# A change to a kernel

A Trainium2 kernel in Tile. Each change is traced through the code before it is run; then its result is given, and at the end why.

## The inputs

From the reference program:

~~~python
D_MODEL = 1024
BATCH = 1
SEQ = 1024
DEPTH = 2
GRID_W = 64
CTX_LEN = 256
N_MIXERS = 3
EPS = 1e-6
S5_GROUP = 16
S5_GROUPS = D_MODEL // S5_GROUP
S5_STATE = 64
ML_HEADS = 4
ML_HEAD_DIM = D_MODEL // ML_HEADS
ML_CHUNK = 64
ML_CONV = 3
NA_HEADS = 16
NA_HEAD_DIM = D_MODEL // NA_HEADS
NA_WIN_ROWS = 8
NA_WIN_COLS = 16
ROPE_BASE = 10000.0
D_FF = 128 * ((8 * D_MODEL // 3 + 127) // 128)
FFN_CONV = 3
F32 = jnp.float32
kernel_name = 'hybrid_s5_mlstm_natten_flow_block'
_drawn_inputs = setup_inputs
def setup_inputs(seed: int = 0) -> dict:
    key = jax.random.key(seed)
    ks = iter(jax.random.split(key, 40))
    def nrm(shape, std):
        return std * jax.random.normal(next(ks), shape, F32)
    D, F = D_MODEL, D_FF
    G, P, GC = S5_GROUPS, S5_STATE, S5_GROUP
    H = ML_HEADS
    n_a = len(range(0, DEPTH, N_MIXERS))
    n_b = len(range(1, DEPTH, N_MIXERS))
    n_c = len(range(2, DEPTH, N_MIXERS))
    inp = {}
    inp['x'] = nrm((BATCH, SEQ, D), 1.0)
    inp['c'] = nrm((BATCH, D), 1.0)
    inp['ctx'] = nrm((BATCH, CTX_LEN, D), 1.0)
    inp['c_ctx'] = nrm((D,), 1.0)
    inp['ada_w'] = nrm((DEPTH, D, 6 * D), 0.5 * D ** -0.5)
    inp['ada_b'] = nrm((DEPTH, 6 * D), 0.02)
    inp['norm1_g'] = 1.0 + nrm((DEPTH, D), 0.02)
    inp['norm2_g'] = 1.0 + nrm((DEPTH, D), 0.02)
    inp['ffn_w_in'] = nrm((DEPTH, D, 2 * F), D ** -0.5)
    inp['ffn_conv'] = nrm((DEPTH, FFN_CONV, 2 * F), FFN_CONV ** -0.5)
    inp['ffn_w_out'] = nrm((DEPTH, F, D), F ** -0.5)
    inp['s5_lam_re'] = -0.5 + nrm((n_a, 2, G, P), 0.01)
    inp['s5_lam_im'] = math.pi * jnp.arange(P, dtype=F32) + nrm((n_a, 2, G, P), 0.01)
    inp['s5_log_dt'] = jax.random.uniform(next(ks), (n_a, 2, G), F32, math.log(1e-3), math.log(1e-1))
    inp['s5_b_re'] = nrm((n_a, 2, G, P, GC), (2 * GC) ** -0.5)
    inp['s5_b_im'] = nrm((n_a, 2, G, P, GC), (2 * GC) ** -0.5)
    inp['s5_c_re'] = nrm((n_a, 2, G, GC, P), 0.5)
    inp['s5_c_im'] = nrm((n_a, 2, G, GC, P), 0.5)
    inp['s5_d'] = nrm((n_a, D), 0.5)
    inp['s5_glu_w'] = nrm((n_a, D, 2 * D), D ** -0.5)
    inp['s5_glu_b'] = nrm((n_a, 2 * D), 0.02)
    inp['ml_w_in'] = nrm((n_b, D, 4 * D), D ** -0.5)
    inp['ml_conv'] = nrm((n_b, ML_CONV, 2 * D), ML_CONV ** -0.5)
    inp['ml_w_if'] = nrm((n_b, 2, D, 2 * H), 0.1 * D ** -0.5)
    inp['ml_b_if'] = jnp.concatenate(
        [nrm((n_b, 2, H), 0.1), jnp.linspace(3.0, 6.0, H, dtype=F32) + nrm((n_b, 2, H), 0.1)], axis=-1)
    inp['ml_norm_g'] = 1.0 + nrm((n_b, D), 0.02)
    inp['ml_w_out'] = nrm((n_b, D, D), D ** -0.5)
    inp['na_w_qkv'] = nrm((n_c, D, 3 * D), D ** -0.5)
    inp['na_rpb'] = nrm((n_c, NA_HEADS, 2 * NA_WIN_ROWS - 1, 2 * NA_WIN_COLS - 1), 0.1)
    inp['na_w_out'] = nrm((n_c, D, D), D ** -0.5)
    inp['final_g'] = 1.0 + nrm((D,), 0.02)
    return inp
def setup_inputs(seed=0):
    import zlib
    import numpy as np
    out = dict(_drawn_inputs(seed))
    spreads = {}
    factors = {'ctx': 3.217,
     'norm1_g': 8.0,
     'norm2_g': 6.474,
     's5_lam_re': 64.0,
     's5_glu_b': 8.0,
     'ml_w_if': 8.0,
     'ml_norm_g': 64.0,
     'final_g': 8.22,
     'c_ctx': 3.256,
     'ml_conv': 4.027}
    for name, (base, spread) in spreads.items():
        noise = np.random.default_rng([zlib.crc32(name.encode()), seed]).standard_normal(out[name].shape)
        drawn = base * np.exp(spread * noise) if base else spread * noise
        out[name] = jnp.asarray(drawn.astype(out[name].dtype))
    for name, factor in factors.items():
        out[name] = (out[name] * factor).astype(out[name].dtype)
    return out
~~~

## The kernel

This version passes the check below. Parts that the changes do not touch are left out, as marked.

~~~python
import math
from contextlib import ExitStack, nullcontext
import numpy as np
import concourse.bass as bass
import concourse.tile as tile
from concourse import mybir
from concourse._compat import with_exitstack
import concourse._compat as _compat
def _warn_once_fixed(msg, *args, **kwargs):
    kwargs.pop("level", None)
_compat.warn_once_per_call_stack = _warn_once_fixed
_compat.log.warn_once_per_call_stack = _warn_once_fixed
# ... lines 13 to 25 left out
KT = 8
SEQ = 1024
CTX = 256
# ... lines 29 to 32 left out
NG, GC, NP = 64, 16, 64
L = 8
NCH = 160
NCC = 32
NH, DH = 4, 256
def raw(ap, off, dims):
    return bass.AP(tensor=ap.tensor, offset=ap.offset + off, ap=[list(ap.ap[0])] + [list(d) for d in dims])
# ... lines 40 to 50 left out
def constants():
    p = np.arange(128)
    ident = np.eye(128)
# ... lines 54 to 57 left out
    return np.ascontiguousarray(np.concatenate([ident, sel, mask8, mask16, sel32], axis=1).astype(np.float32))
# ... lines 59 to 72 left out
    e.row = {}
# ... lines 74 to 76 left out
        e.row[name] = r
        r += n
    assert r == 128
    e.ident = kc[:, 0:128]
# ... lines 81 to 93 left out
def prelude_params(e, psum, pool, ins):
# ... lines 95 to 97 left out
    ps = psum.tile([128, 512], F32, name="ps", tag="tr", bufs=3)
# ... lines 99 to 103 left out
    rb = pool.tile([128, 128], F32, name="rowsb", tag="rowsb")
    nc.scalar.dma_start(rb[:96], flat_rows(ins["ada_b"]))
    ps = psum.tile([128, 512], F32, name="ps", tag="tr", bufs=3)
    nc.tensor.transpose(ps[:, :96], rb[:96], e.ident[:96, :96])
    nc.vector.tensor_copy(e.adab, ps[:, :96])
def prelude_conv(e, psum, pool, ins):
    nc = e.nc
    fc = flat_rows(ins["ffn_conv"])
    for i, n in ((0, 128), (128, 128), (256, 8)):
        rb = pool.tile([128, 128], F32, name="rowsb", tag="rowsb")
        nc.sync.dma_start(rb[:n], fc[i:i + n])
        ps = psum.tile([128, 512], F32, name="ps", tag="tr", bufs=3)
# ... lines 116 to 191 left out
class Norm:
# ... lines 193 to 199 left out
        self.sq = f"nsq{e.norms % 2}"
    def square(self, k):
# ... lines 202 to 205 left out
        else:
            sq = self.pool.tile([128, n], F32, name="nsq", tag=self.sq)
# ... lines 208 to 210 left out
    def columns(self):
# ... lines 212 to 215 left out
        self.ps = self.psum.tile([128, 512], F32, name="nps", tag=self.tag)
        ss = self.ps[:, 508:512]
        for j, a in enumerate(self.at):
            nc.tensor.matmul(ss[:, j:j + 1], lhsT=self.acc[:, a:a + 128], rhs=e.ones[:, 0:1], start=j == 0, stop=True,
                             skip_group_check=True)
# ... lines 221 to 225 left out
    def modulate(self, hi, lo, layer, which):
        e, nc, c0, n = self.e, self.e.nc, self.c0, self.n
        r = self.columns()
        rb = self.ps
        for j, a in enumerate(self.at):
            nc.tensor.transpose(rb[:, a:a + 128], r[:, j:j + 1].to_broadcast([128, 128]), e.ident)
        sg = segs(c0, n)
# ... lines 233 to 245 left out
def load_split(e, pool, w, m, bufs=3, rb=2):
    nc = e.nc
    r = pool.tile([128, KT, 128], F32, name="wraw", tag="wraw", bufs=rb)
    nc.sync.dma_start(r, w[:, m * 128:(m + 1) * 128].rearrange("(k p) m -> p k m", p=128))
    wh = pool.tile([128, KT, 128], F32R, name="wh", tag="wh", bufs=bufs)
    wl = pool.tile([128, KT, 128], F32R, name="wl", tag="wl", bufs=bufs)
    split(nc, wh, wl, r)
    return wh, wl
def mm3(nc, outs, wh, wl, rhs, kt=KT, outer=False):
# ... lines 255 to 261 left out
def glu(e, ins, x, yscr, wp, pu, po, between):
# ... lines 263 to 265 left out
    with ExitStack() as ctx:
        tp = ctx.enter_context(tc.tile_pool(name="gt", bufs=2, reuse_waits="tile"))
# ... lines 268 to 280 left out
        for t in range(10):
            src = cin[t * 128:(t + 1) * 128] if t < 2 else xin[(t - 2) * 128:(t - 1) * 128]
# ... lines 283 to 286 left out
                pt = po.tile([128, 4, 128], F32, name="pt", tag="o")
# ... lines 288 to 291 left out
        for zz, (c0, c1) in zip(z, GLU_PARTS):
            n = c1 - c0
            for m in range(KT):
                us = []
                for half in (1, 0):
                    wh, wl = load_split(e, wp, w, m + 8 * half)
# ... lines 298 to 315 left out
def ffn(e, ins, x, layer, passes, groups, npool, wp, pu, po, H, norm, order, all_in=None, done=None):
    nc, tc = e.nc, e.tc
    w_in, w_out = ins["ffn_w_in"][layer], ins["ffn_w_out"][layer]
# ... lines 319 to 321 left out
    with ExitStack() as ctx:
        pools = {n: ctx.enter_context(tc.tile_pool(name="f" + n, bufs={"t": 1}.get(n, 2), reuse_waits="tile")) for n in order}
        gp, tp, vp = (pools[n] for n in "gtv")
        def in_group(ip, m0, gsz, first):
# ... lines 326 to 329 left out
            for mi in range(gsz):
                mms = (m0 + mi, m0 + mi + FT)
                ws = [load_split(e, wp, w_in, mm) for mm in mms]
# ... lines 333 to 371 left out
                        wr = vp.tile([128, gmax, 128], F32, name="vraw", tag="vraw", bufs=4)
# ... lines 373 to 504 left out
    def tile(self, shape, dt, name, tag=None):
        if (tag or name) not in self.d:
            self.d[tag or name] = self.take(*shape[1:])
        t = self.d[tag or name][:shape[0]]
        return t if dt is F32 else t.bitcast(dt)
PIECE = 8
TRI = ((0, 3), (3, 3), (6, 2))
def s5(e, ctx, ins, yscr, rp):
# ... lines 513 to 516 left out
    dram = ctx.enter_context(tc.tile_pool(name="s5d", bufs=1, space=DRAM))
    lag = dram.tile([NG, 16, 15, 16], F32, name="lag")
    ps = ctx.enter_context(tc.tile_pool(name="s5p", bufs=2, space=PSUM, reuse_waits="tile"))
# ... lines 520 to 528 left out
    X = xp.tile([128, 8 * NCH * 2 * 8], F32, name="X")
# ... lines 530 to 553 left out
            pt = ps.tile([128, 4, 2, NG], F32, name="pt", tag="tr", bufs=3)
# ... lines 555 to 570 left out
    pt = ps.tile([128, 512], F32, name="pt", tag="tr", bufs=3)
# ... lines 572 to 581 left out
    S = sp.take(8, NG)
# ... lines 583 to 594 left out
    t0, t1, rd, qr, qi, nr = S[:, 3], S[:, 4], S[:, 5], S[:, 6], S[:, 7], S[:, 1]
# ... lines 596 to 631 left out
    for h0 in range(0, 16, 4):
        pt = ps.tile([128, 4, 2, NG], F32, name="pt", tag="tr", bufs=3)
        for h in range(4):
            nc.tensor.transpose(pt[:, h].rearrange("p r g -> p (r g)"), raw(braw, h0 + h, [[16, 128]]), e.ident)
        nc.scalar.copy(Bn[:, :, :, h0:h0 + 4].rearrange("p r g h -> p h r g"), pt)
    C = load_c(Cf, craw)
    nc.sync.dma_start(sel32, ins["kc"][:, N_CONST:])
# ... lines 639 to 646 left out
    for i in range(2):
        sq = junk[i].rearrange("p (j f) -> p j f", f=128)
        nc.scalar.activation(sq, xc_raw[:, i], AF.Square)
        nc.vector.tensor_reduce(ssc[:, i], sq, op=OP.add, axis=mybir.AxisListType.X)
    nc.gpsimd.tensor_add(ssc[:, 0], ssc[:, 0], ssc[:, 1])
    pt = ps.tile([128, 512], F32, name="pt", tag="tr", bufs=3)
# ... lines 653 to 655 left out
    for i in range(2):
        nc.gpsimd.tensor_mul(xxs[i].rearrange("p (g j h) -> p j g h", g=8, h=16), xc_raw[:, i].rearrange("p j (g h) -> p j g h", h=16),
                       R[:, 1].unsqueeze(2).unsqueeze(3).to_broadcast([128, 8, 8, 16]))
    def regroup(j, eng):
        o = xs[:, :, 16 * j:16 * j + 16]
        i = uf[:, 1024 * j:1024 * j + 1024].rearrange("p (g h) -> p g h", h=16)
        if eng is nc.scalar:
            nc.scalar.activation(o, i, AF.Copy, scale=R[:, 0, j:j + 1])
# ... lines 664 to 676 left out
    ada_group(e, ps, ins["ada_w"], 0, 0, adaw_next, adas, 256, True)
    ada_gain(e, 0, 0, True)
    for s in range(2):
        for i, vec in enumerate((e.gain[:, 0, 0, s], e.mod[:, 0, 0, :, s])):
            nc.vector.tensor_mul(mx[:, 2 * i + s], vec.unsqueeze(2).to_broadcast([128, 8, 8]),
                                 e.mask8.unsqueeze(1).to_broadcast([128, 8, 8]))
    pt = ps.tile([128, 512], F32, name="pt", tag="v", bufs=3)
    nc.tensor.matmul(pt[:, :256], lhsT=e.sel, rhs=mx.rearrange("p a k g -> p (a k g)"), start=True, stop=True)
    nc.vector.tensor_copy(usc, pt[:, :256].rearrange("p (a s g) -> p a s g", a=2, s=2))
    def u_ctx(i):
        for h in range(2):
            pt = ps.tile([128, 4, 4, NCC], F32, name="pt", tag="tr", bufs=3)
            for g in range(4):
                nc.tensor.transpose(pt[:, g].rearrange("p a c -> p (a c)"), xxs[i][:, (4 * h + g) * 128:(4 * h + g + 1) * 128], e.ident)
            for g in range(4):
                o = raw(u, (32 * i + 4 * h + g) * NCH, [[8 * NCH, 4], [1, NCC]])
                sc, sh = (raw(usc, (a * 2 + 1) * NG + 32 * i + 4 * h + g, [[8, 4], [0, NCC]]) for a in range(2))
                nc.vector.tensor_mul(o, pt[:, g], sc)
                nc.gpsimd.tensor_add(o, o, sh)
    def u_piece(q):
        for h in range(2):
            pt = ps.tile([128, 4, 128], F32, name="ut", tag="tr", bufs=3)
            for g in range(4):
                gg = q * 8 + 4 * h + g
                nc.tensor.transpose(pt[:, g], xs[:, gg], e.ident)
            for g in range(4):
                gg = q * 8 + 4 * h + g
                sc, sh = (usc[:, a, 0, gg:gg + 1] for a in range(2))
                if (gg * KN['ud'] + KN['uo']) % 8 < KN['ud']:
                    nc.vector.tensor_scalar(u[:, gg, NCC:], pt[:, g], sc, sh, op0=OP.mult, op1=OP.add)
                else:
                    nc.scalar.activation(u[:, gg, NCC:], pt[:, g], AF.Identity, scale=sc, bias=sh)
# ... lines 709 to 712 left out
    nc.gpsimd.tensor_mul(dbc, dbc, e.mask16.unsqueeze(1).to_broadcast([128, 16, 16]))
    nc.gpsimd.memset(cb, 0.0)
    def ba_half(i, eng, tmp):
        ba = bap.tile([128, 4, 2, 128], F32, name="ba")
        with tc.issue_after(last.ins) if eng is nc.gpsimd else nullcontext():
            cmul_table(nc, eng, tmp, ba, QB[:, :, :, 4 * i:4 * i + 4], Bn[:, :, 4 * i:4 * i + 4], 4, False)
        return ba
    def ba_transpose(i, ba, t):
        for g in range(0, 4, 2):
            pt = ps.tile([128, 2, 2, 128], F32, name="pt", tag="tr", bufs=3)
            for a in range(2):
                for r in range(2):
                    nc.tensor.transpose(pt[:, a, r], ba[:, g + a, r], e.ident)
            nc.scalar.copy(t[:, 4 * (i % 2) + g:4 * (i % 2) + g + 2], pt)
    def lag_piece(i, bas):
# ... lines 728 to 732 left out
        for a, ba in enumerate(bas):
            for r in range(2):
                for g in range(4):
                    nc.tensor.matmul(pk[32 * g:32 * g + 32, a], lhsT=cb[:, 4 * a + g, r], rhs=ba[:, g, r],
                                     start=r == 0, stop=r == 1, skip_group_check=True)
        nc.scalar.copy(KT, pk[:, 0:2])
        for a in range(2):
            nc.tensor.transpose(pk[:, 2 + a], KT[:, a], e.ident)
        dirs = e.ident.rearrange("p (g d o) -> p d g o", d=2, o=16)
        k0 = pk[32 * q:32 * q + 16, 0]
        for a in range(2):
            for w, d in ((112, 0), (0, 1)):
                nc.tensor.matmul(k0[:, 64 * a:64 * a + 64], lhsT=KT[:, a, w:w + 16], rhs=dirs[:, d], start=d == 0, stop=d == 1,
                                 skip_group_check=True)
# ... lines 747 to 756 left out
    def v_piece(i, t, split):
        nc.gpsimd.memset(X5[:, i, 0], 0.0)
        for a, n in TRI:
            pv = [ps.tile([128, 3, NCH], F32, name="pv", tag="v", bufs=3) for _ in range(2)]
            for r in range(2):
                for g in range(n):
# ... lines 763 to 768 left out
                    for c0, c1 in ((0, NCC), (NCC, NCH)):
                        nc.tensor.matmul(pv[r][b, g, c0:c1], lhsT=w[:, b], rhs=raw(u, gg * NCH + c1 - 1, [[-1, c1 - c0]]),
# ... lines 771 to 776 left out
                for c0, c1, p0 in ((0, NCC, NCC), (NCC + 1, NCH, NCH - 1)):
                    dst = raw(X[b], i * 2560 + p0 * 16 + r * 8 + a, [[1, n], [-16, c1 - c0]])
                    copy_on(nc.vector, nc, dst, pv[r][b, :n, c0:c1])
# ... lines 780 to 782 left out
    for i in range(8):
# ... lines 784 to 792 left out
        if i == 4:
            for r in range(2):
                nc.scalar.copy(QC[f, r], P[f, r, 1:9])
                nc.scalar.copy(QC[b, r], raw(P[b, r], 8 * NG, [[-NG, 8], [1, NG]]))
                nc.scalar.copy(A2[:, 0, r], P[:, 0, 8])
            nc.scalar.activation(A2[:, 1, 0], P[:, 1, 8], AF.Copy, scale=-1.0)
# ... lines 799 to 821 left out
    def toeplitz(i):
        n = 8
        T = tp_.tile([128, n, 128], F32, name="T")
        for j in range(8):
            src = lag[i * n:(i + 1) * n].rearrange("g h l o -> h g (l o)")[:, :, (7 - j) * 16:(15 - j) * 16]
            nc.sync.dma_start(T[16 * j:16 * j + 16], src)
        for g0, m in TRI:
            pt = ps.tile([128, 3, NCH], F32, name="pt2", tag="v", bufs=3)
            for g in range(m):
                nc.tensor.matmul(pt[:, g], lhsT=T[:, g0 + g], rhs=u[:, i * n + g0 + g], start=True, stop=True)
# ... lines 832 to 836 left out
    prelude_conv(e, ps, rp, ins)
# ... lines 838 to 840 left out
    def reverse(eng, p0, q0):
        A = raw(X[b], p0 * 16, [[2560, 8], [1, 64]])
        B = raw(X[b], q0 * 16, [[2560, 8], [-16, 4], [1, 16]])
# ... lines 844 to 849 left out
    with tc.manual_schedule(engines={nc.scalar.engine}):
        for s in range(1, NCH - 1):
            nc.vector.tensor_mul(tb2, A1, raw(X, s * 16 + 8, [[-8, 2], [2560, 8], [1, 8]]))
# ... lines 853 to 855 left out
            if s in parts:
                ada_group(e, ps, ins["ada_w"], *parts[s], lambda: late.tile([128, 4, 256], F32, name="adaw"), sw, 256)
# ... lines 858 to 868 left out
    for i in range(8):
        for a, n in TRI:
            g0 = i * PIECE + a
            py = ps.tile([128, 3, NCH], F32, name="py", tag="tr", bufs=3)
# ... lines 873 to 878 left out
        for j in range(8):
            dst = yscr[i * 128:(i + 1) * 128].rearrange("(g o) i c -> i o g c", o=16)[j]
            nc.sync.dma_start(dst, u[16 * j:16 * j + 16, i * PIECE:(i + 1) * PIECE])
NTOK = CTX + SEQ
CH = 256
NEG = -1e30
def ml_constants():
    nf = 64
    inv = 10000.0 ** (-np.arange(nf) / nf)
    inv = inv.astype(np.float32)
    out = []
    for n in (16, 64):
        ang = (np.arange(n, dtype=np.float32)[None, :] * inv[:, None]).astype(np.float32)
        c, s = np.cos(ang.astype(np.float64)), np.sin(ang.astype(np.float64))
        out += [np.concatenate([c, c]), np.concatenate([s, -s])]
# ... lines 894 to 900 stand in the diff
    nc = e.nc
    w_if, b_if = ins["ml_w_if"][0], ins["ml_b_if"][0]
    wr = wp.tile([128, KT, 128], F32, name="gwr", tag="wraw", bufs=2)[:, 0:2, :64].rearrange("p d (k g) -> p d k g", g=8)
    wz = wp.tile([128, KT, 128], F32, name="gwz", tag="wraw", bufs=2)
    nc.gpsimd.memset(wz, 0.0)
    bias = wp.tile([128, 1], F32, name="gb", tag="wb", bufs=1)
    nc.vector.memset(bias, 0.0)
    for d in range(2):
        nc.sync.dma_start(wr[:, d], w_if[d].rearrange("(k p) g -> p k g", p=128))
        for j in range(2):
            o = 64 * d + 32 * j
            nc.vector.tensor_copy(wz[:, :, o:o + 4], wr[:, d, :, 4 * j:4 * j + 4])
            nc.sync.dma_start(bias[o:o + 4], b_if[d, 4 * j:4 * j + 4].rearrange("(g o) -> g o", o=1))
    gh = wp.tile([128, KT, 128], F32R, name="gwh", tag="wh")
    gl = wp.tile([128, KT, 128], F32R, name="gwl", tag="wl")
    split(nc, gh, gl, wz)
    return gh, gl, bias
def mlstm(e, ins, x, xpool, npool, wpool, left, H, T, hpool):
    nc, tc = e.nc, e.tc
    w_in, w_out = ins["ml_w_in"][0], ins["ml_w_out"][0]
    c0r = e.row["ml_conv"]
    ctx = e.mctx
    dram = ctx.enter_context(tc.tile_pool(name="mld", bufs=1, space=DRAM))
    xd = dram.tile([128, KT, SEQ], F32, name="xd")
    qd = dram.tile([NH, 128, 2, SEQ], F32, name="qd")
    kd = dram.tile([NH, 128, 2, NTOK], F32, name="kd")
    vd = dram.tile([NH, 128, 10, DH], F32, name="vd")
    od = dram.tile([NH, 128, 2, SEQ], F32, name="od")
    zd = dram.tile([NH, 128, 2, SEQ], F32, name="zd")
    rowd = dram.tile([2, NH, 2, SEQ], F32, name="rowd")
    decd = dram.tile([2, NH, 8], F32, name="decd")
    pctx = ExitStack()
    ps = pctx.enter_context(tc.tile_pool(name="mps", bufs=4, space=PSUM, reuse_waits="tile"))
    tp = hpool.enter_context(tc.tile_pool(name="mt", bufs=2, side="right", reuse_waits="tile"))
    hp2 = hpool.enter_context(tc.tile_pool(name="h2", bufs=1, side="right", reuse_waits="tile"))
    T += [hp2.tile([128, 10 * 258], F32R, name=f"g{i}") for i in range(2)]
    def blocks(with_ctx):
        return ([[0]] if with_ctx else []) + [[1, 2], [3, 4]]
    def project(wh, wl, ps_, halo):
        nb = len(ps_)
        u = ps.tile([128, 2, 512], F32, name="u", tag="u", bufs=2)
        mm3(nc, [u[:, i, :256 + 2 * halo] for i in range(nb)], wh, wl,
            lambda k, i, part: H[ps_[i]](part, k)[:, 1 - halo:257 + halo])
        return u
# ... lines 945 to 951 stand in the diff
            wl = wp.tile([128, 4, DH], F32R, name="wl", tag="wl", bufs=3)
            split(nc, wh, wl, r)
            ws.append((wh, wl))
        def products(p):
            u = ps.tile([128, 2, 2, DH], F32, name="u", tag="u", bufs=2)
            for i, b in enumerate(p):
                for t in range(2):
                    for k in range(KT):
                        w = ws[k // 4]
                        for j, (hp, wq) in enumerate(((0, 0), (1, 0), (0, 1))):
                            nc.tensor.matmul(u[:, i, t], lhsT=H[b](hp, k)[:, 1 + 128 * t:129 + 128 * t],
# ... lines 963 to 968 left out
    ga = ap.tile([128, NTOK], F32, name="ga")
    gh, gl, bias = gate_weights(e, ins, wpool)
    value_products = values(0, wpool)
    def early(b):
        u = project(gh, gl, [b], 0)
        nc.scalar.activation(ga[:, b * 256:(b + 1) * 256], u[:, 0, :256], AF.Identity, bias=bias)
        value_products([b])
    early(0)
    early(1)
    for b in left:
        Norm(e, npool, ps, x, ML_BLOCKS[b][0] - 1, 258, "m", nc.vector if b == left[-1] else None).modulate(
            lambda k: H[b](0, k), lambda k: H[b](1, k), 1, 0)
    for k in range(KT):
        nc.sync.dma_start(xd[:, k], x[:, k, LAT0:LAT0 + SEQ])
    for b in (2, 3, 4):
        early(b)
    xpool.close()
# ... lines 986 to 992 stand in the diff
    def gate_rows():
        gctx = ExitStack()
        gp = gctx.enter_context(tc.tile_pool(name="mg", bufs=1, reuse_waits="tile"))
        lf = gp.tile([128, NTOK], F32, name="lf")
        nc.scalar.activation(lf, ga, AF.Abs)
        nc.scalar.activation(lf, lf, AF.Exp, scale=-1.0)
        nc.scalar.activation(lf, lf, AF.Ln, bias=1.0)
        nc.vector.scalar_tensor_tensor(lf, ga, 0.0, lf, op0=OP.min, op1=OP.subtract)
        gi = gp.tile([64, NTOK], F32, name="gi")
        gf = gp.tile([64, NTOK], F32, name="gf")
        nc.gpsimd.memset(gi, 0.0)
        nc.gpsimd.memset(gf, 0.0)
        def turned(ap, a, n):
            return raw(ap, a + n - 1, [[-1, n]])
        for dst, src, o in ((gi, ga, 0), (gf, lf, 32)):
# ... lines 1008 to 1015 stand in the diff
        nc.gpsimd.memset(rst[:, 1].rearrange("p (c n) -> p c n", n=CH)[:, :, 0:1], NEG)
        b = gp.tile([64, NTOK], F32, name="b")
        g = gp.tile([64, NTOK], F32, name="g")
        M = gp.tile([64, NTOK], F32, name="M")
        nc.vector.tensor_tensor_scan(b, rst[:, 0], gf, 0.0, op0=OP.mult, op1=OP.add)
        nc.vector.tensor_sub(g, gi, b)
        nc.vector.tensor_tensor_scan(M, rst[:, 1], g, 0.0, op0=OP.add, op1=OP.max)
        mp = gp.tile([64, 8], F32, name="mp")
        me = gp.tile([64, 8], F32, name="me")
        nc.vector.memset(mp, 0.0)
        nc.vector.memset(me, 0.0)
        for c in range(5):
            z = (c + 1) * CH - 1
            nc.vector.tensor_max(me[:, c:c + 1], mp[:, c:c + 1], M[:, z:z + 1])
            nc.vector.tensor_add(mp[:, c + 1:c + 2], me[:, c:c + 1], b[:, z:z + 1])
        def ch(t):
            return t.rearrange("p (c n) -> p c n", n=CH)
        def bc(t):
            return t[:, 0:5].unsqueeze(2).to_broadcast([64, 5, CH])
        nc.vector.tensor_max(ch(M), ch(M), bc(mp))
        nc.vector.tensor_add(b, b, M)
# ... lines 1037 to 1053 stand in the diff
        nc.scalar.activation(de, de, AF.Exp)
        for d in range(2):
# ... lines 1056 to 1074 stand in the diff
            part = "qkvo".index(kind)
            if kind == "v":
                products = values(h, wp)
                for p in blocks(True):
                    products(p)
# ... lines 1080 to 1086 stand in the diff
                    lat = t0 >= CTX
                    u = project(wh, wl, p, 1 if kind in "qk" else 0)
                    s = tp.tile([128, 2, 256], F32, name="s", tag="s")
                    sv = s[:, :nb]
                    if kind == "o":
                        nc.scalar.activation(sv, u[:, :nb, :256], AF.Tanh, scale=0.5)
                        nc.vector.tensor_scalar(sv, sv, 0.5, 0.5, op0=OP.mult, op1=OP.add)
                        nc.sync.dma_start(od[h, :, j, t0 - CTX:t0 - CTX + n], sv.rearrange("p b n -> p (b n)"))
                        continue
                    cw = [e.par[:, c0r + 16 * a + m:c0r + 16 * a + m + 1] for a in range(3)]
                    nc.scalar.activation(sv, u[:, :nb, 1:257], AF.Copy, scale=cw[1])
                    nc.vector.scalar_tensor_tensor(sv, u[:, :nb, 0:256], cw[0], sv, op0=OP.mult, op1=OP.add)
# ... lines 1099 to 1101 left out
                    nc.scalar.activation(tv, sv, AF.Tanh, scale=0.5)
                    nc.vector.scalar_tensor_tensor(sv, tv, 1.0, sv, op0=OP.add, op1=OP.mult)
                    if not lat:
# ... lines 1105 to 1110 left out
                    r0 = (t0 - CTX) // 64
                    def table(i, sl=slice(0, 128)):
                        t = mc[sl, b0 + i * nt:b0 + (i + 1) * nt]
                        sh = [sl.stop - sl.start, 8, 64]
                        return t[:, r0:r0 + 8].unsqueeze(2).to_broadcast(sh) if j == 0 else t.unsqueeze(1).to_broadcast(sh)
# ... lines 1116 to 1122 left out
                    dst = qd[h, :, j, t0 - CTX:t0 - CTX + n] if kind == "q" else kd[h, :, j, t0:t0 + n]
                    nc.sync.dma_start(dst, s.rearrange("p b n -> p (b n)"))
    ng = e.row["ml_norm_g"]
    def head(h):
        q = hd.tile([128, 2, SEQ], F32, name="q", tag="q")
        k = hd.tile([128, 2, NTOK], F32, name="k", tag="k")
        v = hd.tile([128, 10, DH + 1], F32, name="v", tag="v")
        nc.sync.dma_start(k, kd[h])
        nc.gpsimd.memset(v[:, :, DH:], 1.0)
        nc.sync.dma_start(v[:, :, :DH], vd[h])
        nc.sync.dma_start(q, qd[h])
        hs = hd.tile([128, 8, DH], F32, name="hs", tag="hs")
        sk = hd.tile([128, 4, 3, 128], F32, name="sk", tag="sk")
        C = [None, None]
        KW = {}
        def weighted(t, dirs):
            pk = ps.tile([128, 2, 128], F32, name="pk", tag="m")
# ... lines 1140 to 1146 stand in the diff
                else:
                    nc.vector.tensor_scalar(w, pk.rearrange("p a b -> p (a b)"), sc, None, op0=OP.mult)
                KW[t, d] = w
        def update(d, ci, tiles):
            kw = []
            for t in tiles:
                if (t, d) not in KW:
                    weighted(t, [d] if t in (2, 3, 8, 9) else [d, 1 - d])
                kw.append(KW.pop((t, d)))
            new = hw.tile([128, 2, DH + 1], F32, name="C", tag=f"C{d}")
            for a in range(2):
                pc = ps.tile([128, 512], F32, name="pc", tag="m")
                for i, t in enumerate(tiles):
                    nc.tensor.matmul(pc[:, :DH + 1], lhsT=kw[i][:, a * 128:(a + 1) * 128], rhs=v[:, t],
                                     start=i == 0, stop=i == 1)
                if C[d] is None:
                    nc.scalar.copy(new[:, a], pc[:, :DH + 1])
                else:
                    nc.vector.scalar_tensor_tensor(new[:, a], C[d][:, a], dec[:, d, h, ci:ci + 1], pc[:, :DH + 1],
                                                   op0=OP.mult, op1=OP.add)
            C[d] = new
        def scores(j):
            S = ps.tile([128, 2, CH], F32, name="S", tag="m")
            for a in range(2):
                for kk in range(2):
                    nc.tensor.matmul(S[:, a], lhsT=k[:, kk, CTX + j * CH + a * 128:CTX + j * CH + (a + 1) * 128],
                                     rhs=q[:, kk, j * CH:(j + 1) * CH], start=kk == 0, stop=kk == 1)
            return S
# ... lines 1175 to 1191 stand in the diff
            if first:
                S = scores(j)
                S4 = S.rearrange("p a (b n) -> p (a b) n", n=128)
                nc.scalar.copy(sk[:, j, 0:2], raw(S, 0, [[CH + 128, 2], [1, 128]]))
                nc.scalar.copy(sk[:, j, 2], S4[:, 2 * to + so])
                nc.vector.tensor_mul(dw[:, 0:2], dw[:, 0:2], raw(S, 0, [[CH + 128, 2], [1, 128]]))
                nc.vector.tensor_mul(dw[:, 2], dw[:, 2], S4[:, 2 * so + to])
            else:
                nc.vector.tensor_mul(dw, dw, sk[:, j])
            dn = hw.tile([128, 2], F32, name="dn", tag="dn")
            po = []
            for b in range(2):
                o = ps.tile([128, 512], F32, name="po", tag="m")
                ov = o[:, :DH + 1]
                src = [(dw[:, b], v[:, 2 + 2 * j + b])]
                if b == to:
                    src.append((dw[:, 2], v[:, 2 + 2 * j + so]))
                for i, (w, vv) in enumerate(src):
                    nc.tensor.matmul(ov, lhsT=w, rhs=vv, start=i == 0, stop=False)
                for a in range(2):
                    nc.tensor.matmul(ov, lhsT=qs[:, a, b * 128:(b + 1) * 128], rhs=C[d][:, a], start=False, stop=a == 1)
                nc.scalar.activation(dn[:, b:b + 1], o[:, DH:DH + 1], AF.Abs)
                po.append(o)
            nc.vector.tensor_max(dn, dn, flo[:, 2 * j:2 * j + 2, d, h])
            nc.vector.reciprocal(dn, dn)
            for b in range(2):
                o, hv, rd = po[b][:, :DH], hs[:, 2 * j + b], dn[:, b:b + 1]
                if first:
                    nc.scalar.activation(hv, o, AF.Copy, scale=rd)
                else:
                    nc.vector.scalar_tensor_tensor(hv, o, rd, hv, op0=OP.mult, op1=OP.add)
        for d in range(2):
            update(d, 0, (0, 1))
        for st in range(4):
            for d, j in ((0, st), (1, 3 - st)):
                outputs(d, j, st < 2)
                if st < 3:
# ... lines 1229 to 1235 stand in the diff
        new_rsqrt(e, nc.vector, hw, rs, ss, 8, "hr")
        o = hd.tile([128, 2, SEQ], F32, name="o", tag="q")
        nc.sync.dma_start(o, od[h])
        for t in range(8):
            nc.scalar.activation(hs[:, t], hs[:, t], AF.Copy, scale=rs[:, t:t + 1])
        for a in range(2):
            g = e.par[:, ng + 2 * h + a:ng + 2 * h + a + 1]
            for t0 in (0, 4):
                pt = ps.tile([128, 4, 128], F32, name="pt", tag="m")
                for t in range(4):
                    nc.tensor.transpose(pt[:, t], hs[:, t0 + t, a * 128:(a + 1) * 128], e.ident)
                ov = o[:, a, t0 * 128:(t0 + 4) * 128]
# ... lines 1248 to 1252 left out
    hd = hps.enter_context(tc.tile_pool(name="mhd", bufs=1, reuse_waits="tile"))
    hw = hps.enter_context(tc.tile_pool(name="mhw", bufs=2, reuse_waits="tile"))
    for h in range(NH):
        in_proj(h, "kvqo" if h else "kq")
        if h < NH - 1:
# ... lines 1258 to 1264 left out
    wp = octx.enter_context(tc.tile_pool(name="mow", bufs=2, side="right", reuse_waits="tile"))
# ... lines 1266 to 1268 left out
    def split_out(h, src, at):
        zt = [(zp2 if at else zp).tile([128, 2, SEQ], F32R, name=f"z{p}", tag=f"z{p}{at}") for p in "hl"]
        split(nc, *zt, src)
        return zt
    def weights_out(pool, h0, n, m, tags, bufs, w=128):
        r = pool.tile([128, n, w], F32, name="vraw", tag=tags[0], bufs=bufs)
        nc.sync.dma_start(r, w_out[DH * h0:DH * h0 + 128 * n, m * 128:m * 128 + w].rearrange("(k p) m -> p k m", p=128))
        wh = pool.tile([128, n, w], F32R, name="vh", tag=tags[1], bufs=bufs)
        wl = pool.tile([128, n, w], F32R, name="vl", tag=tags[2], bufs=bufs)
        split(nc, wh, wl, r)
        return wh, wl
    def project_out(z, weights, c0, widths, pool, tag):
        for m in range(KT):
            wh, wl = weights(m)
            a = c0
            for w in widths:
                u = pool.tile([128, 512], F32, name="ou", tag=tag, bufs=2)
                mm3(nc, [u[:, :w]], wh, wl, lambda k, _, part: z[k // 2][part][:, k % 2, a:a + w], kt=2 * len(z))
# ... lines 1287 to 1289 left out
    z3 = head(NH - 1)
    nc.gpsimd.memset(x2[:, :, LAT0 - 1:LAT0], 0.0)
    nc.gpsimd.memset(x2[:, :, LAT0 + SEQ:], 0.0)
    for k in range(KT):
        nc.sync.dma_start(x2[:, k, LAT0:LAT0 + SEQ], xd[:, k])
    z = []
    for h in range(NH - 1):
        zr = zp2.tile([128, 2, SEQ], F32, name="zr", tag="zr")
        nc.sync.dma_start(zr, zd[h])
        z.append(split_out(h, zr, h))
    project_out(z, lambda m: weights_out(wp, 0, 6, m, ("vraw", "vh", "vl"), 2), 0, (512, 512), ps, "u")
# ... lines 1301 to 1303 left out
    w3 = [weights_out(wp3, NH - 1, 2, 4 * q, (f"r{q}", f"h{q}", f"l{q}"), 1, 512) for q in range(2)]
    def last_weights(m):
        return [t[:, :, m % 4 * 128:(m % 4 + 1) * 128] for t in w3[m // 4]]
    z = [split_out(NH - 1, z3, 0)]
# ... lines 1308 to 1315 left out
class Final:
    def __init__(self, e, ctx, ins, out, npool):
# ... lines 1318 to 1321 left out
        fg = ins["final_g"]
        nc.sync.dma_start(self.g, bass.AP(tensor=fg.tensor, offset=fg.offset, ap=[[0, 128], [1, D]]))
    def block(self, x, b, psum):
# ... lines 1325 to 1327 left out
        for t in range(2):
            ot = self.pool.tile([128, D], F32, name="ot")
            for h in range(2):
                pt = psum.tile([128, 512], F32, name="pt", tag="o")
                for k in range(4):
                    nc.tensor.transpose(pt[:, k * 128:(k + 1) * 128], x[:, 4 * h + k, c0 + t * 128:c0 + (t + 1) * 128], e.ident)
                hs = slice(h * 512, (h + 1) * 512)
                nc.vector.scalar_tensor_tensor(ot[:, hs], pt, r[:, t:t + 1], self.g[:, hs], op0=OP.mult, op1=OP.mult)
            r0 = b * 256 + t * 128
            nc.sync.dma_start(self.out[r0:r0 + 128], ot)
@with_exitstack
def tile_hybrid_block(ctx: ExitStack, tc: tile.TileContext, ins, out):
# ... lines 1340 to 1342 left out
    dram = ctx.enter_context(tc.tile_pool(name="scr", bufs=1, space=DRAM))
    yscr = dram.tile([D, L, NCH], F32, name="yscr")
    with ExitStack() as c1:
        rp = c1.enter_context(tc.tile_pool(name="rows", bufs=1, side="right"))
        prelude(e, ctx, ins, rp)
        s5(e, c1, ins, yscr, rp)
# ... lines 1349 to 1352 left out
    wp = xc.enter_context(tc.tile_pool(name="w", bufs=3, reuse_waits="tile"))
# ... lines 1354 to 1359 left out
    T = []
    def H0(b):
        return lambda part, k: T[2 * (b % 3) + part][:, k * W0:(k + 1) * W0]
# ... lines 1363 to 1368 left out
    def between():
        hp = hc.enter_context(tc.tile_pool(name="h", bufs=1, side="right", reuse_waits="tile"))
        T.extend(hp.tile([128, KT * W0], F32R, name=f"h{i}") for i in range(6))
        norm0(0)
        norm0(1)
    glu(e, ins, x, yscr, wp, pu, po, between)
    T1 = [T[i] for i in (2, 3, 4, 5, 0, 1)]
# ... lines 1376 to 1388 left out
    ffn(e, ins, x, 0, P0, (3, 3, 3, 3, 3, 3, 2, 2), npool, wp, pu, po, H0, norm0, "gtv",
# ... lines 1390 to 1393 left out
    tail = mlstm(e, ins, x, xc, npool, wp, (3, 4), [H1(b) for b in range(5)], T1, hc)
    x, xc = next(tail)
    npool = xc.enter_context(tc.tile_pool(name="nrm2", bufs=2, reuse_waits="tile"))
    hp = xc.enter_context(tc.tile_pool(name="h3", bufs=1, reuse_waits="tile"))
# ... lines 1398 to 1400 left out
    wp = xc.enter_context(tc.tile_pool(name="w2", bufs=3, reuse_waits="tile"))
# ... lines 1402 to 1407 left out
    fin = Final(e, xc, ins, out[0], npool)
# ... lines 1409 to 1411 left out
    ffn(e, ins, x, 1, P1, (3, 3, 3, 3, 3, 3, 2, 2), npool, wp, pu, po, H2, norm1, "vtg", done=done1)
# ... lines 1413 to 1416 left out
def kernel(**inputs):
# ... lines 1418 to 1420 left out
    given = {k: np.ascontiguousarray(inputs[k]) for k in _INS}
    given["kc"] = constants()
    given["kml"] = ml_constants()
# ... lines 1424 to 1427 left out
    out = nc.dram_tensor("out_0_dram", (1, SEQ, D), F32, kind="ExternalOutput").ap()
# ... lines 1429 to 1432 left out
~~~

## The check

Each version is built for the chip and then run in the instruction-level simulator with its race detector on. The run must end, and the outputs must be finite and agree with the reference within bounds. A version can fail by a data race, a semaphore race, a deadlock, NaN or inf, wrong values, a read of memory that it has not written, or a refusal by the build. The simulator fills memory that was never written with NaN and refuses most reads of bytes that still belong to an earlier tile. Tile gives a tile its slot at its first write; tiles of one tag take their slots in the order in which the code first writes them, while other ready work may be reordered; a deadlock over slots is found when the kernel is built. The race detector takes semaphore waits and drains, with what follows from them, as order. Queue order serves between TensorE's matmuls and transposes, except in the row-tile case below; on another engine it does not order a compute instruction's write after an earlier compute instruction's read, whatever the distance. It also counts as data races, when nothing orders them, two engines on one PSUM bank and 32-partition quadrant, reads included; two matmuls from different row tiles of one tiling mode into one bank and quadrant; and two Pool instructions in which different Q7 cores both read or both write the same 16 partitions, the cores being counted from each operand's start partition. A wait on an engine's compute instruction covers its earlier compute instructions. Most reads of SBUF or PSUM bytes last written under another tensor's name are refused, padding included.

## Change 1, to the kernel above

~~~diff
--- before.py
+++ after.py
@@ -894,7 +894,7 @@
     rope = np.concatenate(out, axis=1)
     p = np.arange(128)
     later = np.where(p[:, None] > p[None, :], 1e30, 0.0)
-    return np.concatenate([rope / 32, rope / 2, later, later.T], axis=1).astype(np.float32)
+    return np.concatenate([rope / 32, rope / 2, later, later.T, np.eye(128)[::-1]], axis=1).astype(np.float32)
 N_ML = 2 * 160 + 256
 ML_BLOCKS = [(CTX0, 256)] + [(LAT0 + 256 * b, 256) for b in range(4)]
 def gate_weights(e, ins, wp):
@@ -945,7 +945,7 @@
     def values(h, wp):
         ws = []
         for i in range(2):
-            r = wp.tile([128, 4, DH], F32, name="wraw", tag="wraw", bufs=2 if wp is wpool else 1)
+            r = wp.tile([128, 4, DH], F32, name="wraw", tag="wraw", bufs=2)
             nc.sync.dma_start(r, w_in[512 * i:512 * (i + 1), 2 * D + DH * h:2 * D + DH * (h + 1)]
                               .rearrange("(k p) m -> p k m", p=128))
             wh = wp.tile([128, 4, DH], F32R, name="wh", tag="wh", bufs=3)
@@ -986,7 +986,7 @@
     wp = hpool.enter_context(tc.tile_pool(name="mw", bufs=2, side="right", reuse_waits="tile"))
     keep = ctx.enter_context(tc.tile_pool(name="mk", bufs=1, reuse_waits="tile"))
     mc = keep.tile([128, N_ML], F32, name="mc")
-    nc.sync.dma_start(mc, ins["kml"])
+    nc.sync.dma_start(mc, ins["kml"][:, :N_ML])
     col = keep.tile([128, 10, 4, NH], F32, name="col")
     flo = keep.tile([128, 8, 2, NH], F32, name="flo")
     dec = keep.tile([128, 2, NH, 8], F32, name="dec")
@@ -1008,8 +1008,9 @@
             nc.vector.tensor_copy(dst[0:4], src[o:o + 4])
             for a, n in ((0, CTX), (CTX, SEQ)):
                 nc.vector.tensor_copy(dst[32:36, a:a + n], turned(src[64 + o:68 + o], a, n))
-        n12 = gp.tile([128, 2, NTOK], F32, name="n12")
-        rst = n12[:64]
+        rst = gp.tile([64, 2, NTOK], F32, name="rst")
+        rev = gp.tile([128, 128], F32, name="rev")
+        nc.sync.dma_start(rev, ins["kml"][:, N_ML:])
         nc.gpsimd.memset(rst[:, 0], 1.0)
         nc.gpsimd.memset(rst[:, 1], 0.0)
         nc.gpsimd.memset(rst[:, 0].rearrange("p (c n) -> p c n", n=CH)[:, :, 0:1], 0.0)
@@ -1037,17 +1038,11 @@
         wi, ws = gi, gf
         nc.vector.tensor_sub(ch(wi), ch(M), bc(mp))
         nc.vector.tensor_sub(ch(ws), ch(g), bc(me))
-        n1, n2, mn, wn = n12[:, 0], n12[:64, 1], ga[:64], lf[:64]
-        nc.gpsimd.memset(n1, 0.0)
-        nc.gpsimd.memset(n2, 0.0)
-        jobs = ((n1, 0, g, None, 1.0), (n1, 64, ws, AF.Exp, 1.0), (n2, 0, b, AF.Exp, -1.0), (wn, 0, wi, AF.Exp, -1.0),
-                (mn, 0, M, None, 1.0))
-        for dst, o, src, fn, sc in jobs:
-            nc.scalar.activation(dst[o:o + 4], src[0:4], fn or AF.Copy, scale=sc)
-            for a, n in ((0, CTX), (CTX, SEQ)):
-                nc.scalar.activation(dst[o + 32:o + 36, a:a + n], turned(src[32:36], a, n), fn or AF.Copy, scale=sc)
+        fl = b
+        for t, sc in ((wi, -1.0), (ws, 1.0), (fl, -1.0)):
+            nc.scalar.activation(t, t, AF.Exp, scale=sc)
         for d in range(2):
-            for i, t in enumerate((mn, wn)):
+            for i, t in enumerate((M, wi)):
                 nc.sync.dma_start(rowd[d, :, i], t[32 * d:32 * d + 4, CTX:])
         de = gp.tile([64, 8], F32, name="de")
         nc.vector.tensor_sub(de, mp, me)
@@ -1056,19 +1051,27 @@
             nc.sync.dma_start(decd[d], de[32 * d:32 * d + 4])
         nc.sync.dma_start(dec.rearrange("p d h c -> p (d h c)"),
                           bass.AP(tensor=decd.tensor, offset=decd.offset, ap=[[0, 128], [1, 2 * NH * 8]]))
-        for t0 in range(0, 10, 4):
-            n = min(4, 10 - t0)
-            pt = ps.tile([128, 4, 128], F32, name="pt", tag="m")
-            for t in range(n):
-                nc.tensor.transpose(pt[:, t], n1[:, (t0 + t) * 128:(t0 + t + 1) * 128], e.ident)
-            for t in range(n):
-                nc.vector.tensor_copy(col[:, t0 + t], pt[:, t].rearrange("p (q r) -> p q r", r=32)[:, :, 0:4])
-        for t0 in range(0, 8, 4):
-            pt = ps.tile([128, 4, 64], F32, name="pt", tag="m")
-            for t in range(4):
-                nc.tensor.transpose(pt[:, t], n2[:, CTX + (t0 + t) * 128:CTX + (t0 + t + 1) * 128], e.ident[:64, :64])
-            for t in range(4):
-                nc.vector.tensor_copy(flo[:, t0 + t], pt[:, t].rearrange("p (q r) -> p q r", r=32)[:, :, 0:4])
+        back = gp.tile([128, 3, 10, NH], F32, name="back")
+        for t0, n in ((0, 2), (2, 4), (6, 4)):
+            lat = t0 >= 2
+            for qs in ((0, 1), (2,))[:1 + lat]:
+                pt = ps.tile([128, 2, 4, 64], F32, name="pt", tag="m")
+                for i, q in enumerate(qs):
+                    for t in range(n):
+                        nc.tensor.transpose(pt[:, i, t], (g, ws, fl)[q][:, (t0 + t) * 128:(t0 + t + 1) * 128],
+                                            e.ident[:64, :64])
+                z = 11 - t0 - n + 1 if lat else 0
+                for i, q in enumerate(qs):
+                    fw = flo[:, t0 - 2:t0 - 2 + n, 0] if q == 2 else col[:, t0:t0 + n, 2 * q]
+                    nc.vector.tensor_copy(fw, pt[:, i, :n, 0:4])
+                    nc.vector.tensor_copy(back[:, q, z:z + n], raw(pt, i * 256 + (n - 1) * 64 + 32, [[-64, n], [1, 4]]))
+        pt = ps.tile([128, 3, 10, NH], F32, name="pt", tag="m")
+        ptf, bf = (t.rearrange("p q t h -> p (q t h)") for t in (pt, back))
+        nc.tensor.matmul(ptf[:, 0:80], lhsT=rev, rhs=bf[:, 0:80], start=True, stop=True)
+        nc.tensor.matmul(ptf[:, 88:120], lhsT=rev, rhs=bf[:, 88:120], start=True, stop=True, skip_group_check=True)
+        for q in range(2):
+            nc.vector.tensor_copy(col[:, :, 2 * q + 1], pt[:, q])
+        nc.vector.tensor_copy(flo[:, :, 1], pt[:, 2, 2:])
         gctx.close()
     def in_proj(h, kinds="kvqo"):
         for kind in kinds:
@@ -1080,7 +1083,7 @@
                 continue
             for j in range(2):
                 m = part * 8 + 2 * h + j
-                wh, wl = load_split(e, wp, w_in, m, bufs=3, rb=1)
+                wh, wl = load_split(e, wp, w_in, m, bufs=3)
                 for p in blocks(kind == "k"):
                     n, t0 = 256 * len(p), 256 * p[0]
                     nb = len(p)
@@ -1140,7 +1143,7 @@
             for a in range(2):
                 nc.tensor.transpose(pk[:, a], k[:, a, t * 128:(t + 1) * 128], e.ident)
             for i, d in enumerate(dirs):
-                w = hw.tile([128, DH], F32, name="kw", tag=f"kw{i}", bufs=4)
+                w = hw.tile([128, DH], F32, name="kw", tag=f"kw{i}", bufs=3)
                 sc = col[:, t, 2 + d, h:h + 1]
                 if d == 0:
                     nc.scalar.activation(w, pk.rearrange("p a b -> p (a b)"), AF.Copy, scale=sc)
@@ -1175,17 +1178,21 @@
         def outputs(d, j, first):
             t0 = j * CH
             rw = hd.tile([128, 2, CH], F32, name="rw", tag=f"rw{d}", bufs=2)
-            src = rowd[d, h, 0, t0:t0 + CH]
+            r0 = SEQ - t0 - CH if d else t0
+            src = rowd[d, h, 0, r0:r0 + CH]
             nc.sync.dma_start(rw, bass.AP(tensor=src.tensor, offset=src.offset, ap=[[0, 128], [SEQ, 2], [1, CH]]))
-            M, W = rw[:, 0], rw[:, 1]
+            def row(i, a, *dims):
+                sg = -1 if d else 1
+                o = i * CH + (CH - 1 - a if d else a)
+                return raw(rw, o, [[sg * st, n] for st, n in dims])
             qs = hw.tile([128, 2, CH], F32, name="qs", tag="qs")
-            nc.gpsimd.tensor_mul(qs, q[:, :, t0:t0 + CH], W.unsqueeze(1).to_broadcast([128, 2, CH]))
+            nc.gpsimd.tensor_mul(qs, q[:, :, t0:t0 + CH], row(1, 0, (0, 2), (1, CH)))
             dw = hw.tile([128, 3, 128], F32, name="dw", tag="dw")
             msk = mc[:, 320 + 128 * d:448 + 128 * d]
-            nc.vector.tensor_add(dw[:, 0:2], M.rearrange("p (a n) -> p a n", n=128),
+            nc.vector.tensor_add(dw[:, 0:2], row(0, 0, (128, 2), (1, 128)),
                                  msk.unsqueeze(1).to_broadcast([128, 2, 128]))
             so, to = (0, 1) if d == 0 else (1, 0)
-            nc.scalar.activation(dw[:, 2], M[:, to * 128:(to + 1) * 128], AF.Exp, scale=-1.0,
+            nc.scalar.activation(dw[:, 2], row(0, to * 128, (1, 128)), AF.Exp, scale=-1.0,
                                  bias=col[:, 2 + 2 * j + so, d, h:h + 1])
             for a in range(2):
                 nc.scalar.activation(dw[:, a], dw[:, a], AF.Exp, scale=-1.0, bias=col[:, 2 + 2 * j + a, d, h:h + 1])
@@ -1229,7 +1236,7 @@
                     update(d, st + 1, (2 + 2 * j, 3 + 2 * j) if d == 0 else (3 + 2 * j, 2 + 2 * j))
         ss = hw.tile([128, 8], F32, name="ss", tag="ss")
         for t in range(8):
-            sq = hw.tile([128, DH], F32, name="sq", tag="sq")
+            sq = hw.tile([128, 3, 128], F32, name="dw", tag="dw").rearrange("p a n -> p (a n)")[:, :DH]
             nc.scalar.activation(sq, hs[:, t], AF.Square, accum_out=ss[:, t:t + 1])
         nc.vector.tensor_scalar(ss, ss, 1.0 / DH, EPS, op0=OP.mult, op1=OP.add)
         rs = hw.tile([128, 8], F32, name="rs", tag="rs")
~~~

### Trace

1. The hunks in order.
 - `ml_constants`: 128 columns `np.eye(128)[::-1]` appended to `kml`.
 - `values`: tag `wraw` gets `bufs=2` always.
 - `mc` loads `[:, :N_ML]`.
 - `gate_rows`: `rst` becomes its own `[64, 2, NTOK]` tile; `rev` `[128, 128]` is loaded.
 - The five `jobs` go; three in-place `Exp` take their place, and `rowd` is fed from `M` and `wi`.
 - New transposes, `back`, a reversing matmul and copies to `col` and `flo`, PSUM tag `m`.
 - `load_split` takes `rb=2`.
 - `kw{i}` goes from `bufs=4` to `bufs=3`.
 - `outputs` reads `rw` backwards for d=1.
 - `sq` takes its slot from tag `dw`.

2. Constants. Each rope table has 16·2 + 64·2 = 160 columns, so `rope/32` and `rope/2` give 320, and the masks 256: 576 = `N_ML`. `[:, N_ML:]` is then exactly 128 columns and matches `rev`. `mc` keeps its layout, so `mc[:, 320 + 128 * d:...]` still hits the masks.

3. Are the 64-row sources written on every row before the transposes? `gi` and `gf` are memset to 0 on all 64 rows, both halves of `rst` are memset, and the scans write `b` and `M` in full. `g`, `wi`, `ws` and `b` are then rewritten over 64 rows, with `mp` and `me` memset. Idle rows hold 0 and turn into 1 under `Exp`. No unwritten byte is read.

4. Does the reversed order map back? Latent position p holds token 1535 − p, so tile t holds natural tile 11 − t, reversed inside. For t0=2, n=4, z = 6: `back[6+k]` takes tile 5 − k, whose natural tile is 6 + k. For t0=6, z = 2, the same sum holds. For context, n=2 and z=0: `back[k]` takes tile 1 − k. The raw offset `i * 256 + (n - 1) * 64 + 32` with step −64 fits strides 256 and 64 of `pt`. The mapping holds.

5. The reversing matmul. `rev` is antidiagonal, so output row m gets row 127 − m. Columns 80 to 87 (`back[:, 2, 0:2]`) are never written, and the two matmuls read 0:80 and 88:120, skipping them. The copies read q 0 and 1, then `pt[:, 2, 2:]`, which is 88 on. The second `start=True` clears bits of the bank but not data, as the Trainium skill's PSUM page states, and nothing accumulates afterwards. Both write one full-array tile position. Could an inf times zero arise? The floor is exp(−m) with m at least the input gate's preactivation, which is only tens in size, so no.

6. `rowd` for d=1 is now in scan order. Natural a in chunk j is at SEQ − 1 − t0 − a = r0 + 255 − a. `row(0, 0, (128, 2), (1, 128))` gives offset 255 with steps −128, −1, ending at 0. `row(1, 0, (0, 2), (1, CH))` starts at 256 + 255 and ends at 256. Both stay in `rw`. For d=0 the offsets are as before.

7. Space. `wraw` adds a 4096-byte buffer, `rev` 512, `back` 480. Against that `kw0` and `kw1` give up 1024 each and `sq` 2048. The total cannot be formed from the printed lines. `sq` through `dw`: 384 floats, cut to 256, same width as `hs[:, t]`; each is dead after its activation, so the rotation over two slots closes.

8. Can tag `kw1` live with three slots? `weighted` writes `kw0` for dirs[0] and `kw1` for dirs[1], and `KW` keeps the second until `KW.pop`. By hand:
 - Start, `update(0, 0, (0, 1))`: `kw1` gets (0,1) and (1,1). `update(1, 0, (0, 1))` pops both. Two live, then none.
 - st=0: d=0 uses tiles 2, 3; d=1 uses 9, 8. All are in `(2, 3, 8, 9)`, so only `kw0` is written.
 - st=1, d=0, j=1: tiles 4, 5 with dirs `[0, 1]`. `kw1` gets (4,1), (5,1).
 - st=1, d=1, j=2: tiles (7, 6) with dirs `[1, 0]`. `kw1` gets (7,0), then (6,0).
 
 Neither (4,1) nor (5,1) has been read by then: their readers are in st=2, d=1, j=1, `update(1, 3, (5, 4))`. (7,0) and (6,0) are read in st=2, d=0, j=2, `update(0, 3, (6, 7))`. Four tiles have to be held at once, and the tag has three slots.

9. Could reordering free a slot first? The write of (6,0) needs one of (4,1), (5,1), (7,0) released.
 - (7,0): its readers are the i=1 matmuls of `update(0, 3, (6, 7))`. In each `pc` the i=0 matmul, with `start=i == 0`, uses (6,0), so the first write of that `pc` waits for the blocked write.
 - (4,1) and (5,1): their readers write the `pc` tiles of `update(1, 3, ...)`, tag `m`. Tiles of one tag are first written in code order, and the `pc` of `update(0, 3, ...)` comes earlier in tag `m`. That earlier one cannot be first written before (6,0) exists.
 
 So (6,0) waits on a slot, every slot waits on a matmul, and every such matmul sits behind the first write of a `pc` that needs (6,0). The loop closes on any priority order.

10. Does an alternative release exist? The guard `if (t, d) not in KW` rewrites nothing, and `st < 3` keeps the st=2 updates in. With four slots the four tiles fit exactly. Nothing in the printed loop pops an entry earlier. The cycle stands for the first head already.

11. `load_split(..., bufs=3)` only restores `rb=2`: each `wraw` is read by its own `split`, so no holding arises there.

12. Weighing. The reversal arithmetic, the written rows and the matmul columns close. The space growth is uncertain but small and partly paid back. The `kw1` count is certain on every schedule: four live tiles, three slots, and a tag order on `m` that bars the only readers that could free one. The forecast is that the build will find a deadlock over slots.

Verdict before the run: it deadlocks (chance of passing: 4 in 100).

### Result

The version deadlocked.

~~~text
DeadlockException: Deadlock detected!
Tile v_18240 (needed by I-18242, InstMemset from kernel.py::1134) is waiting for a slot of tag 'v' (without tag= or offset=, a tile's tag is its name) of pool 'mhd' (bufs=1); all of that tag's slots are held by v_16716.
Tile o_17129 (needed by I-17130, InstDMACopy from kernel.py::1245) is waiting for a slot of tag 'q' of pool 'mhd' (bufs=1); all of that tag's slots are held by q_16714.
Tile rw_18442 (needed by I-18443, InstDMACopy from kernel.py::1183) is waiting for a slot of tag 'rw1' of pool 'mhd' (bufs=2); all of that tag's slots are held by rw_17071, rw_18332.
Tile kw_16964 (needed by I-16965, InstActivation from kernel.py::1149) is waiting for a slot of tag 'kw1' of pool 'mhw' (bufs=3); all of that tag's slots are held by kw_16900, kw_16907, kw_16957.
Tile dw_17075 (needed by I-17077, InstActivation from kernel.py::1195) is waiting for a slot of tag 'dw' (without tag= or offset=, a tile's tag is its name) of pool 'mhw' (bufs=2); all of that tag's slots are held by dw_17014, dw_17049.
Tile qs_17073 (needed by I-17074, InstTensorTensor from kernel.py::1189) is waiting for a slot of tag 'qs' (without tag= or offset=, a tile's tag is its name) of pool 'mhw' (bufs=2); all of that tag's slots are held by qs_17012, qs_17047.
Tile rw_18499 (needed by I-18500, InstDMACopy from kernel.py::1183) is waiting for a slot of tag 'rw0' of pool 'mhd' (bufs=2); all of that tag's slots are held by rw_18279, rw_18385.
Tile k_19763 (needed by I-19765, InstDMACopy from kernel.py::1133) is waiting for a slot of tag 'k' (without tag= or offset=, a tile's tag is its name) of pool 'mhd' (bufs=1); all of that tag's slots are held by k_18239.
Tile vraw_21965 (needed by I-21966, InstDMACopy from kernel.py::1282) is waiting for a slot of tag 'vraw' (without tag= or offset=, a tile's tag is its name) of pool 'mow' (bufs=2); all of that tag's slots are held by vraw_21873, vraw_21919.
[cut]
~~~

## Trying a fix

Steps 8 and 9 found this: `kw_16964`, wanting tag `kw1` with `bufs=3` at line 1149, is (6,0); `kw_16900`, `kw_16907`, `kw_16957` are (4,1), (5,1), (7,0). The message is cut. `kw1` needs four slots; `kw0` never holds more than two tiles, so two suffice there.

~~~diff
--- before.py
+++ after.py
@@ -1144,5 +1144,5 @@
                 nc.tensor.transpose(pk[:, a], k[:, a, t * 128:(t + 1) * 128], e.ident)
             for i, d in enumerate(dirs):
-                w = hw.tile([128, DH], F32, name="kw", tag=f"kw{i}", bufs=3)
+                w = hw.tile([128, DH], F32, name="kw", tag=f"kw{i}", bufs=2 + 2 * i)
                 sc = col[:, t, 2 + d, h:h + 1]
                 if d == 0:
~~~

Four `kw1` slots hold all four tiles, and each update reads its two `kw0` tiles before the next update writes that tag in code order, so the loop opens. Two plus four slots take the same 6144 bytes as three plus three, keeping the saving that offsets the second `wraw` buffer. The risks are the peak in `gate_rows`, where `rev` and `back` are added, and a fault in left-out lines that the deadlock hid. The reversal arithmetic holds, so a pass is likely. Chance of passing: 86 in 100.

The patched version passed the check.

The pass confirms that four `kw1` slots, with two for `kw0`, open the cycle. The patch cures the fault and adds no ordering to `kw1`. It gives up the third `kw0` slot, so the next update's `kw0` writes wait sooner for earlier matmuls. The rest of the change stays; the run tested its hunks only together, with these inputs, and the patched version was not run on a chip.

## Why change 1 failed

Tile gives a slot at a tile's first write and frees it only after the last use, so the next first write of a tag is blocked while every slot holds a tile whose last use is still to come. Tiles live at once in code order are the count to make first; fewer slots than that deadlock only where, as here, no reordering can bring one of those last uses before the blocked write. This follows from the slot rules in the check. Before the change, `bufs=4` on `tag=f"kw{i}"` met the peak of the second-direction tiles exactly.

On a chip. The build stops while the instructions are being ordered, so no program exists and nothing reaches a chip.

The trace in hindsight. The forecast was right, by the real cause. Steps 8 and 9 decided it, and both hold.

Step 5's bound, "only tens in size", was a guess about the gate values. Step 7 formed no space total. The patched version keeps the code of steps 2 to 6, so its pass bears out the reversed mapping, the written rows, the skipped columns 80 to 87 and the absence of a harmful inf on the inputs of the check. It also shows that the space fits, with six `kw` slots in all, as many as the change left.

To carry over. When a change lowers `bufs` of a tag whose tiles are kept in a dictionary for a later loop trip, count the tiles live between their first write and their last use after the pop, trip by trip and tag by tag. Then check whether the reader that would free a slot must itself come after the blocked write.
